# A change to a kernel

A Trainium2 kernel in raw Bass for eight cores. Each change is traced through the code before it is run; then its result is given, and at the end why.

## The inputs

From the reference program:

~~~python
D_MODEL = 1024
BATCH = 4
SEQ = 4096
DEPTH = 1
CTX_LEN = 256
GRID_W = 64
D_ATTN = 512
N_HEADS_A = 8
HEAD_DIM = D_ATTN // N_HEADS_A
D_CONV = D_MODEL - D_ATTN
CONV_WIDTH = 31
NA_ROWS = 8
NA_COLS = 16
Q_BLOCK_COLS = 16
K_BLOCK_COLS = Q_BLOCK_COLS + NA_COLS
D_FF = 2816
FFN_CONV_WIDTH = 3
EPS = 1e-6
ATTN_SCALE = HEAD_DIM ** -0.5
SPLITS = [D_ATTN, 2 * D_ATTN, 3 * D_ATTN, 3 * D_ATTN + D_CONV]
kernel_name = 'hybrid_natten_conformer_dit_layer'
def setup_inputs(seed: int = 0) -> dict:
    key = jax.random.key(seed)
    ks = jax.random.split(key, 20)
    D = D_MODEL
    n_in = 3 * D_ATTN + 2 * D_CONV
    def nrm(k, shape, scale):
        return jax.random.normal(k, shape, jnp.float32) * scale
    return {
        'x': nrm(ks[0], (BATCH, SEQ, D), 1.0),
        'c': nrm(ks[1], (BATCH, D), 1.0),
        'ctx': nrm(ks[2], (BATCH, CTX_LEN, D), 1.0),
        'c_ctx': nrm(ks[3], (D,), 1.0),
        'w_mod': nrm(ks[4], (DEPTH, D, 6 * D), D ** -0.5),
        'b_mod': nrm(ks[5], (DEPTH, 6 * D), 0.02),
        'g_norm1': 1.0 + nrm(ks[6], (DEPTH, D), 0.05),
        'w_in': nrm(ks[7], (DEPTH, D, n_in), D ** -0.5),
        'rpb': nrm(ks[8], (DEPTH, N_HEADS_A, 2 * NA_ROWS - 1, 2 * NA_COLS - 1), 0.5),
        'conv_w': nrm(ks[9], (DEPTH, CONV_WIDTH, D_CONV), CONV_WIDTH ** -0.5),
        'conv_b': nrm(ks[10], (DEPTH, D_CONV), 0.02),
        'ln_g': 1.0 + nrm(ks[11], (DEPTH, D_CONV), 0.05),
        'ln_b': nrm(ks[12], (DEPTH, D_CONV), 0.02),
        'w_out': nrm(ks[13], (DEPTH, D, D), D ** -0.5),
        'g_norm2': 1.0 + nrm(ks[14], (DEPTH, D), 0.05),
        'w_up': nrm(ks[15], (DEPTH, D, 2 * D_FF), D ** -0.5),
        'ffn_conv_w': nrm(ks[16], (DEPTH, FFN_CONV_WIDTH, 2 * D_FF), FFN_CONV_WIDTH ** -0.5),
        'ffn_conv_b': nrm(ks[17], (DEPTH, 2 * D_FF), 0.02),
        'w_down': nrm(ks[18], (DEPTH, D_FF, D), D_FF ** -0.5),
        'g_final': 1.0 + nrm(ks[19], (D,), 0.05),
    }
~~~

## The kernel

This version passes the check below. Parts that the changes do not touch are left out, as marked.

~~~python
import numpy as np
from contextlib import ExitStack
import concourse.bass as bass
import concourse.mybir as mybir
from concourse.bass_utils import run_bass_kernel_spmd
F32 = mybir.dt.float32
BF16 = mybir.dt.bfloat16
AF = mybir.ActivationFunctionType
ALU = mybir.AluOpType
D = 1024
NT = 19
NOWN = 16
NQ = 17
TOK = NT * 128
NQT = NQ * 128
DFF = 2816
NFC = 22
EPS = 1e-6
FF_GROUPS = [3, 3, 4, 4, 4, 4]
GSTART = [sum(FF_GROUPS[:i]) for i in range(6)]
GMAX = 4
FF_BLOCKS = [(0, 410), (410, 410), (820, 410), (1230, 410), (1640, 408)]
NTAB = 7
GROUPS = [(0, 4), (4, 4), (8, 4), (12, 4), (16, 3)]
MODS = (8, 9, 10, 11, 20, 21, 22, 23) + tuple(range(12, 20))
NGATE = 8
CN = 410
CBLOCKS = [(0, 410), (410, 410), (820, 410), (1230, 410), (1640, 409)]
NCB = len(CBLOCKS)
UB = CN + 28
UW = CN + 31
H2W = 2 + NOWN * 128
NFRONT = NT + 2
class Engine:
    def __init__(self, e):
        self.e = e
        self.seen = {}
    def wait_ge(self, sem, count):
        if count > self.seen.get(id(sem), 0):
            self.e.wait_ge(sem, count)
            self.seen[id(sem)] = count
class Region:
    def __init__(self, lo, hi):
        self.cur, self.hi = lo, hi
    def take(self, size):
        off = (self.cur + 31) // 32 * 32
        assert off + size <= self.hi, (off, size, self.hi)
        self.cur = off + size
        return off
def front_tiles(g):
    if g == len(GROUPS):
        return [NT, NT + 1]
    return list(range(GROUPS[g][0], GROUPS[g][0] + GROUPS[g][1]))
def group_of(i):
    return next(g for g in range(len(GROUPS) + 1) if i in front_tiles(g))
def nq_of(g):
    t0, n = GROUPS[g]
    return max(0, min(n * 128, (NQ - t0) * 128))
def u_window(b):
    return CBLOCKS[b][0] - 15, CBLOCKS[b][0] + CBLOCKS[b][1] + 16
def u_pieces(g):
    lo = GROUPS[g][0] * 128
    hi = lo + nq_of(g)
    cuts = [(b, max(lo, u_window(b)[0]), min(hi, u_window(b)[1])) for b in range(NCB)]
    return [(b, a, e - a) for b, a, e in cuts if e > a]
def group_before(b):
    return max(g for g in range(len(GROUPS)) if b in [p[0] for p in u_pieces(g)])
def schedule():
    out = [("norm", 0), ("norm", 1), ("modS",), ("modA",), ("turn", 0), ("norm", 2), ("turn", 1), ("norm", 3), ("turn", 2), ("turn", 3)]
    conv = []
    for g in range(len(GROUPS) + 1):
        nxt = front_tiles(g + 1) if g < len(GROUPS) else []
        prep = [[("norm", nxt[0])]] if nxt else []
        for j, i in enumerate(nxt):
            prep += [[("turn", i)] + [("norm", x) for x in nxt[j + 1:j + 2]]]
        if g == len(GROUPS):
            steps = [("kc", ch) for ch in range(4)] + [("vc", t) for t in range(2)]
        else:
            t0, ntl = GROUPS[g]
            steps = [("k", g, ch) for ch in range(4)]
            if nq_of(g):
                steps += [("q", g, ch) for ch in range(4)] + [("u", g, ch) for ch in range(4)]
            steps += [("v", t0 + j) for j in range(ntl)]
        if g == len(GROUPS):
            out += [("eload", h) for h in range(8)]
        every = max(1, (len(steps) - 1) // max(1, len(prep)))
        for k, step in enumerate(steps):
            if prep and k % every == 0:
                out += prep.pop(0)
            out += [step]
            if g < len(GROUPS) or not (conv and conv[0] and conv[0][0] == "convt"):
                out += [x for x in conv[:1] if x]
                conv = conv[1:]
            if g == len(GROUPS):
                out += [("eexp", 2 * k + i) for i in range(2) if k < 4]
            if step == ("u", 0, 3):
                out += [("w4",)]
            if step[:1] == ("u",) and step[2] == 3:
                for b in [b for b in range(NCB) if group_before(b) == g]:
                    if ("convs", b - 1) in conv:
                        conv.insert(conv.index(("convs", b - 1)), ("uload", b))
                    else:
                        conv = [("uload", b)] + conv + [None] * max(0, 4 - len(conv))
                    conv += [("conv", b, c) for c in range(4)] + [("convs", b), ("convr", b)] + [("convt", b, c) for c in range(4)]
        for p in prep:
            out += p
    out += [x for x in conv if x]
    out += [("modload", 0), ("modload", 1)]
    mods = [("mod", k) for k in range(len(MODS))] + [("modB",)]
    out += [("qk", 0), ("qk", 1)]
    for n in range(NQ * 8):
        if n + 2 < NQ * 8:
# ... lines 113 to 158 left out
def pv_steps(m):
    qt, h = m // 8, m % 8
    return ([("pv", m)] + ([("ynorm", qt, h // 4)] if h in (3, 7) else []) + ([("yfin", qt - 1, 1)] if h == 2 and qt else [])
            + ([("yfin", qt, 0)] if h == 6 else []))
def keys_of(qt):
    kts = list(range(max(0, qt - 2), max(qt + 2, 3) + 1))
    tabs = [(0, 2, 2), (2, 5, 2)] if qt == 0 else [(0, 1, 3), (3, 5, 1)] if qt == 1 else [(0, 0, 5)]
    return kts, len(kts), tabs
def blocks_of_tile(t):
    return [bi for bi, (o0, no) in enumerate(FF_BLOCKS) if o0 < (t + 1) * 128 and o0 + no > t * 128]
def build():
    nc = bass.Bass("TRN2", target_bir_lowering=False)
    def din(name, shape):
        return nc.dram_tensor(name, list(shape), F32, kind="ExternalInput").ap()
# ... lines 173 to 194 left out
    out_d = nc.dram_tensor("out", [NOWN * 128, D], F32, kind="ExternalOutput").ap()
# ... lines 196 to 199 left out
    with ExitStack() as top:
        def sem(name):
            return top.enter_context(nc.semaphore(name))
        def sb(region, name, shape, dt):
            size = int(np.prod(shape[1:])) * (2 if dt == BF16 else 4)
            return nc.alloc_sbuf_tensor_at("sb_" + name, list(shape), dt, offset=region.take(size))
        LO, HI = 16512, 229344
        C_END = LO + 10752
        Y_END = C_END + 34816
        K_END = Y_END + 60768
        XM_END = Y_END + 65536
        H2_END = XM_END + 32800
        W_LO = HI - (3 * GMAX * 2048 + 96)
# ... lines 213 to 244 left out
        modT = sb(r, "modT", [128, 48, 2], F32)
        M_END = (r.cur + 31) // 32 * 32
        win = sb(r, "win", [128, 8, 2560], BF16)
        WIN_END = r.cur
# ... lines 249 to 253 left out
        ub = [sb(r, f"ub{i}", [128, 4, UW], BF16) for i in range(3)]
        U4_LO = r.cur
        u4 = sb(r, "u4", [128, 4, 4, UB], BF16)
# ... lines 257 to 277 left out
        E_END = r.cur
# ... lines 279 to 301 left out
        ssq3 = [sb(r, f"ssq3{i}", [128, 1], F32) for i in range(3)]
        rst3 = [sb(r, f"rst3{i}", [128, 1], F32) for i in range(3)]
        r = Region(C_END, Y_END)
        hid = sb(r, "hid", [128, GMAX, NOWN * 128], BF16)
        gl = [sb(r, f"gl{i}", [128, 412], F32) for i in range(2)]
        vl = [sb(r, f"vl{i}", [128, 412], F32) for i in range(2)]
        sl = [sb(r, f"sl{i}", [128, 412], F32) for i in range(2)]
        PSBIG = top.enter_context(nc.psum_tensor("psbig", [128, 8 * 512], F32))
        PS = [PSBIG[:, i * 512:(i + 1) * 512] for i in range(8)]
        d_c, d_cl, d_id, d_g, d_wout, d_xh, d_gf, d_u4 = [sem(n) for n in ("d_c", "d_cl", "d_id", "d_g", "d_wout", "d_xh", "d_gf", "d_u4")]
        d_bst = [sem(f"d_bst{i}") for i in range(3)]
        d_ws = [sem(f"d_ws{i}") for i in range(2)]
        d_gt = [sem(f"d_gt{i}") for i in range(2)]
        d_wm = [sem(f"d_wm{i}") for i in range(2)]
        d_wk, d_wq, d_wag, d_wv = [sem(n) for n in ("d_wk", "d_wq", "d_wag", "d_wv")]
        d_xt = [sem(f"d_xt{i}") for i in range(2)]
        d_xr = [sem(f"d_xr{i}") for i in range(3)]
        d_upg = [sem(f"d_upg{i}") for i in range(2)]
        d_upv = [sem(f"d_upv{i}") for i in range(2)]
        d_dn = [sem(f"d_dn{i}") for i in range(2)]
        d_out = sem("d_out")
        p_ms, p_mod, p_row, p_tr, p_k, p_q, p_g, p_a, p_v, p_kc, p_vc = [
            sem("p_" + n) for n in ("ms", "mod", "row", "tr", "k", "q", "g", "a", "v", "kc", "vc")]
        p_cv, p_s1, p_s2, p_qk, p_pv, p_fin, p_hx, p_op, p_n2, p_ug, p_uv, p_dn = [
            sem("p_" + n) for n in ("cv", "s1", "s2", "qk", "pv", "fin", "hx", "op", "n2", "ug", "uv", "dn")]
# ... lines 327 to 331 left out
        v_init, v_mod, v_A1, v_A2, v_gt, v_xn, v_hm, v_h, v_k, v_u, v_kc, v_vc = [
            sem("v_" + n) for n in ("init", "mod", "A1", "A2", "gt", "xn", "hm", "h", "k", "u", "kc", "vc")]
# ... lines 334 to 339 left out
        ORDER = schedule()
        NTH = {}
        TOTAL = {}
        for step in ORDER:
# ... lines 344 to 346 left out
        USES = []
        for step in ORDER:
            if step[0] == "u":
                USES += [("gate",) + step[1:], step]
            elif step[0] == "convs":
                USES += [("s1",) + step[1:], ("s2",) + step[1:]]
            elif step[0] in ("k", "q", "v", "kc", "vc"):
                USES.append(step)
        def emptied(use):
            if use[0] == "gate":
                return a_sg, NTH[("u",) + use[1:]]
            if use[0] in ("s1", "s2"):
                return v_ln, LN * use[1] + (1 if use[0] == "s1" else 3)
            return {"k": v_k, "q": a_q, "u": v_u, "v": a_v, "kc": v_kc, "vc": v_vc}[use[0]], NTH[use]
        def proj_bank(use):
            n = USES.index(use)
            return (PS[1 + n % 3],) + (emptied(USES[n - 3]) if n >= 3 else (None, 0))
        CBANK = (0, 4, 5, 7)
        LN = 12
        def tm_done(b, c):
            return LN * b + 4 + 2 * c + 2
        def h_buf(g):
            return hT[(g + 1) % 2]
        def last_read_h(g):
            return p_v, NTH[("v", GROUPS[g][0] + GROUPS[g][1] - 1)]
        AUSES = [step for step in ORDER if step[0] in ("qk", "mod")]
        def att_banks(use):
            n = AUSES.index(use)
            pair = (0, 2, 6)[n % 3]
            if n < 3:
                return pair, None, 0
            kind, k = AUSES[n - 3]
            if kind == "qk":
                return pair, a_ex, k + 1
            return (pair, v_gt, k + 1) if k < NGATE else (pair, v_m2, k - NGATE + 1)
        def down_banks(t):
            return 4 + (2 * t) % 4
        def up_nth(gi, bi):
            return NTH[("up", gi, bi, FF_GROUPS[gi] - 1)]
        TUP = TOTAL["up"]
        N_PART = (len(FF_GROUPS) - 1) * NOWN
        def pe():
            q, T = Engine(nc.tensor), nc.tensor
            def project(use, n, lhs, rhs, done):
                ps, emptied, count = proj_bank(use)
                if emptied is not None:
                    q.wait_ge(emptied, count)
                for kc in range(8):
                    mm = T.matmul(ps[:, 0:n], lhs(kc), rhs(kc), start=(kc == 0), stop=(kc == 7))
                mm.then_inc(done, 1)
            for step in ORDER:
                kind = step[0]
                if kind == "modS":
                    q.wait_ge(a_c, 1)
                    for bank, ks in ((0, range(0, 6)), (5, range(6, 8))):
                        q.wait_ge(d_ws[bank // 5], 16)
                        for ch in range(16):
                            for kc in ks:
                                mm = T.matmul(PS[bank][:, ch * 2:ch * 2 + 2], wmS[:, kc, ch * 128:(ch + 1) * 128], ccb[:, kc, :],
                                              start=(kc == ks[0]), stop=(kc == ks[-1]))
                    mm.then_inc(p_ms, 1)
                elif kind == "mod":
                    k = step[1]
                    w = wm[k % 2]
                    q.wait_ge(d_wm[k % 2], 16 * (k // 2 + 1))
# ... lines 412 to 421 left out
                            for kc in range(8):
                                mm = T.matmul(PS[b0][:, 2 * sub:2 * sub + 2], w[:, kc, sub * 128:(sub + 1) * 128], ccb[:, kc, :],
                                              start=(kc == 0), stop=(kc == 7))
                        mm.then_inc(p_mod, 1)
                elif kind == "turn":
                    i = step[1]
                    q.wait_ge(d_id, 16)
                    q.wait_ge(v_xn, i + 1)
                    q.wait_ge(v_hm, i)
                    tps = PS[6].bitcast(BF16)
                    for kc in range(8):
                        mm = T.transpose(tps[:, kc * 128:(kc + 1) * 128], xn[i % 2][:, kc * 128:(kc + 1) * 128], ident[:])
                    mm.then_inc(p_tr, 1)
                elif kind == "k":
                    g, ch = step[1:]
                    n, h = GROUPS[g][1] * 128, h_buf(g)
                    q.wait_ge(v_h, front_tiles(g)[-1] + 1)
                    q.wait_ge(d_wk, 16)
                    project(step, n, lambda kc: win[:, kc, 512 + ch * 128:640 + ch * 128], lambda kc: h[:, kc, 0:n], p_k)
                elif kind == "q":
                    g, ch = step[1:]
                    n, h = nq_of(g), h_buf(g)
                    q.wait_ge(d_wq, 16)
                    project(step, n, lambda kc: win[:, kc, ch * 128:(ch + 1) * 128], lambda kc: h[:, kc, 0:n], p_q)
                elif kind == "u":
                    g, ch = step[1:]
                    n, h = nq_of(g), h_buf(g)
                    q.wait_ge(d_wag, 16)
                    project(("gate", g, ch), n, lambda kc: win[:, kc, 2048 + ch * 128:2176 + ch * 128], lambda kc: h[:, kc, 0:n], p_g)
                    project(step, n, lambda kc: win[:, kc, 1536 + ch * 128:1664 + ch * 128], lambda kc: h[:, kc, 0:n], p_a)
                elif kind == "v":
                    t = step[1]
                    g = group_of(t)
                    j, h = t - GROUPS[g][0], h_buf(g)
                    q.wait_ge(d_wv, 16)
                    project(step, 512, lambda kc: h[:, kc, j * 128:(j + 1) * 128], lambda kc: win[:, kc, 1024:1536], p_v)
                elif kind == "kc":
                    ch, h = step[1], h_buf(len(GROUPS))
                    q.wait_ge(v_h, NFRONT)
                    project(step, 256, lambda kc: win[:, kc, 512 + ch * 128:640 + ch * 128], lambda kc: h[:, kc, 0:256], p_kc)
                elif kind == "vc":
                    t, h = step[1], h_buf(len(GROUPS))
                    project(step, 512, lambda kc: h[:, kc, t * 128:(t + 1) * 128], lambda kc: win[:, kc, 1024:1536], p_vc)
                elif kind == "conv":
                    b, c = step[1:]
                    n, bank = CBLOCKS[b][1], CBANK[c]
                    q.wait_ge(v_mod, 2)
                    q.wait_ge(v_w4, 1)
                    q.wait_ge(d_u4, 256 * (b + 1))
                    if b >= 1:
                        q.wait_ge(v_ln, tm_done(b - 1, c) - 1)
                    for s in range(8):
                        for j in range(4):
                            mm = T.matmul(PS[bank][32 * j:32 * j + 32, 0:n], w4[:, c * 4 + j, s, :],
                                          u4[:, c, j, 4 * s:4 * s + n], start=(s == 0), stop=(s == 7))
                    mm.then_inc(p_cv, 1)
                elif kind == "convs":
                    b = step[1]
                    n = CBLOCKS[b][1]
                    for use, made, src, done in ((("s1", b), a_cvb, cvb, p_s1), (("s2", b), a_sqb, sqb, p_s2)):
                        ps, sm, count = proj_bank(use)
# ... lines 483 to 487 left out
                elif kind == "qk":
# ... lines 489 to 493 left out
                    if n == 0:
                        q.wait_ge(v_ln, LN * NCB)
                        q.wait_ge(v_vc, 2)
                        q.wait_ge(v_kc, 4)
                        q.wait_ge(v_k, TOTAL["k"])
                        q.wait_ge(a_v, NT)
                        q.wait_ge(a_q, TOTAL["q"])
                        q.wait_ge(v_h, NFRONT)
                    if emptier is not None:
                        q.wait_ge(emptier, count)
# ... lines 504 to 527 left out
                elif kind == "oh":
                    q.wait_ge(v_yT, 2 * NQ)
                    q.wait_ge(a_yc, 4 * NCB)
                    q.wait_ge(g_ws, 32)
                    q.wait_ge(v_A2, 1)
# ... lines 533 to 602 left out
        def act():
            q, A = Engine(nc.scalar), nc.scalar
            q.wait_ge(d_c, 48)
            A.activation(ccb[:], cc[:], AF.Silu).then_inc(a_c, 1)
            A.activation(crep[:], cc[:, :, 0:1].broadcast_to([128, 8, 128]), AF.Silu).then_inc(a_cr, 1)
            for step in ORDER:
                kind = step[0]
                if kind == "norm":
                    i = step[1]
                    q.wait_ge(d_xt[i % 2], 16 * (i // 2 + 1))
                    q.wait_ge(g_ms, i - 1)
                    q.wait_ge(p_tr, i - 1)
                    A.activation(xn[i % 2][:], xt[i % 2][:], AF.Square, accum_out=ssq[i % 2][:]).then_inc(a_ssq, 1)
                elif kind == "eexp":
                    h = step[1]
                    q.wait_ge(v_xn, NFRONT)
                    q.wait_ge(v_u, TOTAL["u"])
                    q.wait_ge(d_u4, 256 * NCB)
                    q.wait_ge(d_bst[h % 3], 16 * (h // 3 + 1))
                    A.activation(Etab[:, h, :, :], bst[h % 3][:], AF.Exp).then_inc(a_etab, 1)
                elif kind == "q":
                    g, ch = step[1:]
                    n, c0 = nq_of(g), GROUPS[g][0] * 128
                    q.wait_ge(p_q, NTH[step])
                    A.mul(qT[:, ch, c0:c0 + n], proj_bank(step)[0][:, 0:n], 0.125).then_inc(a_q, 1)
                elif kind == "u":
                    g, ch = step[1:]
                    n = nq_of(g)
                    q.wait_ge(p_g, NTH[step])
                    q.wait_ge(v_u, NTH[step] - 2)
                    A.activation(sg[ch % 2][:, 0:n], proj_bank(("gate", g, ch))[0][:, 0:n], AF.Tanh, scale=0.5).then_inc(a_sg, 1)
                elif kind == "v":
                    t = step[1]
                    q.wait_ge(v_init, 5)
                    q.wait_ge(p_v, NTH[step])
                    A.copy(vaug[:, t, :].rearrange("p (h e) -> p h e", e=65)[:, :, 0:64],
                           proj_bank(step)[0].rearrange("p (h e) -> p h e", e=64)).then_inc(a_v, 1)
                elif kind == "conv":
                    b, c = step[1:]
                    n, ps = CBLOCKS[b][1], PS[CBANK[c]]
                    q.wait_ge(d_cl, 112)
                    q.wait_ge(p_cv, 4 * b + c + 1)
                    q.wait_ge(p_s1, b)
                    A.activation(cvb[:, c, 0:n], ps[:, 0:n], AF.Identity, bias=cbT[:, c:c + 1]).then_inc(a_cvb, 1)
# ... lines 647 to 714 left out
        def dve():
# ... lines 716 to 718 left out
            V.memset(ones[:], 1.0).then_inc(v_init, 1)
            V.memset(ub[0][:, :, 0:15], 0.0).then_inc(v_init, 1)
            V.memset(vaug[:], 1.0).then_inc(v_init, 1)
            V.memset(vcaug[:], 1.0).then_inc(v_init, 1)
            def finish(t):
                q.wait_ge(g_rst3, t + 1)
                q.wait_ge(d_gf, 16)
                V.scalar_tensor_tensor(xm[:, t, :], xm[:, t, :], rst3[t % 3][:, 0:1], gfb[:], ALU.mult, ALU.mult).then_inc(v_fin, 1)
            for step in ORDER:
                kind = step[0]
                if kind == "modS":
                    q.wait_ge(d_c, 48)
                    q.wait_ge(p_ms, 1)
                    V.tensor_tensor(modT[:, 0:16, :], PS[0][:, 0:32].rearrange("p (c t) -> p c t", t=2),
                                    bmT[:, 0:16].unsqueeze(2).broadcast_to([128, 16, 2]), ALU.add).then_inc(v_mod, 1)
                    q.wait_ge(v_mod, 1)
                    V.tensor_tensor(modT[:, 0:16, :], PS[5][:, 0:32].rearrange("p (c t) -> p c t", t=2), modT[:, 0:16, :],
                                    ALU.add).then_inc(v_mod, 1)
                elif kind == "modA":
                    q.wait_ge(v_mod, 2)
                    V.scalar_tensor_tensor(A1[:], modT[:, 8:16, :], 1.0, g1T[:].unsqueeze(2).broadcast_to([128, 8, 2]),
                                           ALU.add, ALU.mult).then_inc(v_A1, 1)
                    V.tensor_copy(SH1[:], modT[:, 0:8, :]).then_inc(v_mod, 1)
                elif kind == "w4":
                    q.wait_ge(d_cl, 112)
                    q.wait_ge(d_g, 16)
                    V.tensor_tensor(w4[:].rearrange("p a s n -> p (a s) n"), id4[:].unsqueeze(1).broadcast_to([128, 128, 32]),
                                    cwT[:].rearrange("p a s -> p (a s)").unsqueeze(2).broadcast_to([128, 128, 32]),
# ... lines 747 to 753 left out
                elif kind == "mod":
# ... lines 755 to 757 left out
                    V.tensor_tensor(modT[:, ch:ch + 2, :], PS[att_banks(step)[0]][:, 0:4].rearrange("p (c t) -> p c t", t=2),
                                    bmT[:, ch:ch + 2].unsqueeze(2).broadcast_to([128, 2, 2]), ALU.add).then_inc(v_m2, 1)
                elif kind == "modB":
                    q.wait_ge(v_m2, len(MODS) - NGATE)
                    V.tensor_copy(SH2[:], modT[:, 24:32, 0]).then_inc(v_mod, 1)
                    V.scalar_tensor_tensor(A2[:], modT[:, 32:40, 0], 1.0, g2T[:], ALU.add, ALU.mult).then_inc(v_A2, 1)
                elif kind == "norm":
                    i = step[1]
                    q.wait_ge(g_rst, i + 1)
                    V.tensor_scalar(xn[i % 2][:], xt[i % 2][:], rst[i % 2][:, 0:1], None, ALU.mult).then_inc(v_xn, 1)
                elif kind == "turn":
                    i = step[1]
                    g = group_of(i)
                    var, j = (0, i - front_tiles(g)[0]) if i < NT else (1, i - NT)
                    hv = h_buf(g)[:, :, j * 128:(j + 1) * 128]
                    q.wait_ge(v_A1, 1)
                    q.wait_ge(p_tr, i + 1)
                    if g >= 2:
                        q.wait_ge(*last_read_h(g - 2))
                    V.tensor_tensor(hv, PS[6].bitcast(BF16)[:, 0:1024].rearrange("p (c t) -> p c t", t=128),
                                    A1[:, :, var:var + 1].broadcast_to([128, 8, 128]), ALU.mult).then_inc(v_hm, 1)
                    q.wait_ge(v_hm, i + 1)
                    V.tensor_tensor(hv, hv, SH1[:, :, var:var + 1].broadcast_to([128, 8, 128]), ALU.add).then_inc(v_h, 1)
                elif kind == "k":
                    g, ch = step[1:]
                    n, c0 = GROUPS[g][1] * 128, GROUPS[g][0] * 128
                    q.wait_ge(p_k, NTH[step])
                    V.tensor_copy(kT[:, ch, c0:c0 + n], proj_bank(step)[0][:, 0:n]).then_inc(v_k, 1)
                elif kind == "u":
                    g, ch = step[1:]
                    n, c0 = nq_of(g), GROUPS[g][0] * 128
                    q.wait_ge(p_a, NTH[step])
                    q.wait_ge(a_sg, NTH[step])
                    q.wait_ge(v_init, 4)
                    pieces = u_pieces(g)
                    for b, a, m in pieces:
                        if b >= 3:
                            q.wait_ge(d_u4, 256 * (b - 2))
                        o = a - u_window(b)[0]
                        op = V.scalar_tensor_tensor(ub[b % 3][:, ch, o:o + m], sg[ch % 2][:, a - c0:a - c0 + m], 1.0,
                                                    proj_bank(step)[0][:, a - c0:a - c0 + m], ALU.add, ALU.mult)
                    op.then_inc(v_u, 1)
                elif kind == "kc":
                    ch = step[1]
                    q.wait_ge(p_kc, ch + 1)
                    V.tensor_copy(kcT[:, ch, :], proj_bank(step)[0][:, 0:256]).then_inc(v_kc, 1)
                elif kind == "vc":
                    t = step[1]
# ... lines 806 to 809 left out
                elif kind == "convs":
                    b = step[1]
                    n, s0 = CBLOCKS[b][1], LN * b
                    q.wait_ge(p_s1, b + 1)
                    V.tensor_scalar(mean[:, 0:n], proj_bank(("s1", b))[0][:, 0:n], 1.0 / 512, None, ALU.mult).then_inc(v_ln, 1)
                    q.wait_ge(v_ln, s0 + 1)
                    V.tensor_tensor(rsd[:, 0:n], mean[:, 0:n], mean[:, 0:n], ALU.mult).then_inc(v_ln, 1)
# ... lines 817 to 857 left out
                elif kind == "oh":
                    q.wait_ge(p_fin, 2 * NQ)
                    V.memset(h2T[:, :, 0:1], 0.0).then_inc(v_h20, 1)
                    q.wait_ge(d_xh, 16)
                    for half in range(2):
                        q.wait_ge(p_hx, half + 1)
# ... lines 864 to 876 left out
                elif kind == "n2c" and step[1] >= 1:
# ... lines 878 to 883 left out
                    q.wait_ge(v_hm2, i)
                    V.tensor_tensor(hv, hv, SH2[:].unsqueeze(2).broadcast_to([128, 8, 128]), ALU.add).then_inc(v_h2, 1)
                elif kind == "dscale":
                    gi, i = step[1:]
# ... lines 888 to 904 left out
                elif kind == "down":
                    gi, t = step[1:]
                    b0 = down_banks(t) * 512
                    q.wait_ge(p_dn, NTH[step])
                    V.tensor_tensor(xm[:, t, :], PSBIG[:, b0:b0 + 1024], xm[:, t, :], ALU.add).then_inc(v_dn, 1)
                    if gi + 1 == len(FF_GROUPS) and t >= 2:
# ... lines 911 to 914 left out
        def pool():
            q, G = Engine(nc.gpsimd), nc.gpsimd
            def rstd3(t):
                q.wait_ge(a_ssq3, t + 1)
                q.wait_ge(v_fin, t - 2)
                G.tensor_scalar(rst3[t % 3][:], ssq3[t % 3][:], 1.0 / D, EPS, ALU.mult, ALU.add).then_inc(g_ms3, 1)
                q.wait_ge(g_ms3, t + 1)
                G.tensor_tensor(rst3[t % 3][:], rst3[t % 3][:], mhalf[:], ALU.pow).then_inc(g_rst3, 1)
            G.dma_start(out=ident[:], in_=ident_d).then_inc(d_id, 16)
            G.dma_start(out=id4[:], in_=id4_d).then_inc(d_g, 16)
            for i, (k0, k1) in enumerate(((0, 6), (6, 8))):
                G.dma_start(out=wmS[:, k0:k1, :], in_=wmod_v[:, k0:k1, 0:2 * D]).then_inc(d_ws[i], 16)
            for n0, n1, landed in ((512, 1024, d_wk), (0, 512, d_wq), (1536, 2560, d_wag), (1024, 1536, d_wv)):
                G.dma_start(out=win[:, :, n0:n1], in_=win_v[:, :, n0:n1]).then_inc(landed, 16)
            q.wait_ge(v_init, 1)
            for step in ORDER:
                kind = step[0]
                if kind == "norm":
                    i = step[1]
                    q.wait_ge(a_ssq, i + 1)
                    q.wait_ge(v_xn, i - 1)
                    G.tensor_scalar(rst[i % 2][:], ssq[i % 2][:], 1.0 / D, EPS, ALU.mult, ALU.add).then_inc(g_ms, 1)
                    q.wait_ge(g_ms, i + 1)
                    G.tensor_tensor(rst[i % 2][:], rst[i % 2][:], mhalf[:], ALU.pow).then_inc(g_rst, 1)
                elif kind == "modload":
                    k = step[1]
                    b = MODS[k]
                    if k < 2:
                        q.wait_ge(p_vc, 2)
                    elif k - 2 < NGATE:
                        q.wait_ge(p_row, k - 1)
                    else:
                        q.wait_ge(p_mod, k - 1 - NGATE)
                    G.dma_start(out=wm[k % 2][:], in_=wmod_v[:, :, b * 256:(b + 1) * 256]).then_inc(d_wm[k % 2], 16)
                elif kind == "wload":
                    q.wait_ge(a_etab, 8)
                    for i in range(2):
                        G.dma_start(out=wout[:, i * 4:(i + 1) * 4, :], in_=wout_v[:, i * 4:(i + 1) * 4, :]).then_inc(d_wout, 16)
                elif kind == "wscale":
                    kc, o = step[1] // 4, (step[1] % 4) * 256
                    q.wait_ge(d_wout, 32)
                    q.wait_ge(v_gt, 4)
                    G.tensor_tensor(wout[:, kc, o:o + 256], wout[:, kc, o:o + 256], gt1b[:, o:o + 256], ALU.mult).then_inc(g_ws, 1)
                elif kind == "load":
                    gi = step[1]
                    j0, n, s = GSTART[gi], FF_GROUPS[gi], gi % 2
                    if gi == 0:
                        q.wait_ge(v_ln, LN * NCB)
                        q.wait_ge(a_yc, 4 * NCB)
                    elif gi == 1:
                        q.wait_ge(p_n2, 17)
                        q.wait_ge(p_op, NOWN)
                    else:
                        q.wait_ge(p_uv, NTH[("up", gi - 2, 4, FF_GROUPS[gi - 2] - 1)])
                    G.dma_start(out=wupg[s][:, :, 0:n * 128], in_=wup_v[:, :, j0 * 128:(j0 + n) * 128]).then_inc(d_upg[s], 16)
                    G.dma_start(out=wupv[s][:, :, 0:n * 128], in_=wup_v[:, :, DFF + j0 * 128:DFF + (j0 + n) * 128]).then_inc(d_upv[s], 16)
                    if gi >= 2:
                        q.wait_ge(p_dn, NTH[("down", gi - 2, NOWN - 1)])
                    G.dma_start(out=wdn[s][:, 0:n, :],
                                in_=wdn_d[j0 * 128:(j0 + n) * 128, :].rearrange("(c p) n -> p c n", p=128)).then_inc(d_dn[s], 16)
                elif kind == "up":
# ... lines 976 to 983 left out
                    if gi >= 1:
                        q.wait_ge(p_dn, NTH[("down", gi - 1, min((o0 + no - 1) // 128, NOWN - 1))])
                    else:
                        q.wait_ge(p_op, NOWN)
# ... lines 988 to 994 left out
        def sp():
            q, S = Engine(nc.sync), nc.sync
            def store(t):
                q.wait_ge(v_fin, t + 1)
                S.dma_start(out=out_d[t * 128:(t + 1) * 128, :], in_=xm[:, t, :]).then_inc(d_out, 16)
            for dst, src in ((cc, c_d), (bmT, bmodT_d), (g1T, g1T_d)):
                S.dma_start(out=dst[:], in_=src).then_inc(d_c, 16)
            for step in ORDER:
                kind = step[0]
                if kind == "norm":
                    i = step[1]
                    src = x_d[i * 128:(i + 1) * 128, :] if i < NT else ctx_d[(i - NT) * 128:(i - NT + 1) * 128, :]
                    q.wait_ge(v_xn, i - 1)
                    S.dma_start(out=xt[i % 2][:], in_=src).then_inc(d_xt[i % 2], 16)
                elif kind == "modA":
                    for dst, src in ((cwT, cw_d), (cbT, cb_d), (lngT, lng_d), (lnbT, lnb_d), (g2T, g2T_d), (fcw, fcw_d), (fcb, fcb_d)):
                        S.dma_start(out=dst[:], in_=src).then_inc(d_cl, 16)
                elif kind == "w4":
                    for n, dst in enumerate((gt1b, gt2b)):
                        S.dma_start(out=dst[:], in_=bmodG_d[n * D:(n + 1) * D].partition_broadcast(128)).then_inc(d_gt[n], 16)
                elif kind == "uload":
                    b = step[1]
                    w = CBLOCKS[b][1] + 28
                    q.wait_ge(p_ms, 1)
                    q.wait_ge(v_u, NTH[("u", group_before(b), 3)])
                    q.wait_ge(p_cv, 4 * b)
                    for j in range(4):
                        for sh in range(4):
                            S.dma_start(out=u4[32 * sh:32 * sh + 32, :, j, 0:w],
                                        in_=ub[b % 3][32 * j:32 * j + 32, :, sh:sh + w]).then_inc(d_u4, 16)
                elif kind == "eload":
                    h = step[1]
                    q.wait_ge(v_xn, NFRONT)
                    q.wait_ge(p_tr, NFRONT)
                    q.wait_ge(a_etab, h - 2)
                    S.dma_start(out=bst[h % 3][:], in_=btab_d[:, h, :, :]).then_inc(d_bst[h % 3], 16)
                elif kind == "oh":
                    q.wait_ge(p_fin, 2 * NQ)
                    S.dma_start(out=xh[:], in_=x_d[2048:2049, :]).then_inc(d_xh, 16)
                elif kind == "op":
                    t = step[1]
                    q.wait_ge(v_ln, LN * NCB)
                    q.wait_ge(a_yc, 4 * NCB)
                    q.wait_ge(v_xm, t - 2)
                    S.dma_start(out=xr[t % 3][:], in_=x_d[t * 128:(t + 1) * 128, :]).then_inc(d_xr[t % 3], 16)
                elif kind == "up" and step[1:] == (0, 0, 0):
                    q.wait_ge(p_op, NOWN)
                    q.wait_ge(p_n2, 17)
                    S.dma_start(out=gfb[:], in_=gfin_d.partition_broadcast(128)).then_inc(d_gf, 16)
                elif kind == "down" and step[1] + 1 == len(FF_GROUPS) and step[2] >= 2:
                    store(step[2] - 2)
# ... lines 1046 to 1055 left out
def _bias_tables(rpb, half):
    H = rpb.shape[0]
    ext = np.concatenate([rpb.reshape(H, -1), np.full((H, 1), -30000.0, np.float32)], axis=1)
    MASK = 15 * 31
# ... lines 1060 to 1062 left out
    for ti, (qt, kt) in enumerate(specs):
# ... lines 1064 to 1073 left out
        KR, R = np.meshgrid(krg, rg, indexing="ij")
        KC, C = np.meshgrid(kcg, cg, indexing="ij")
        RS = np.broadcast_to(rs[None, :], KR.shape)
        CS = np.broadcast_to(cs[None, :], KR.shape)
# ... lines 1078 to 1083 left out
def _colT(v, n):
    return np.ascontiguousarray(v.reshape(n, 128).T)
def make_in_maps(x, c, ctx, c_ctx, w_mod, b_mod, g_norm1, w_in, rpb, conv_w, conv_b, ln_g, ln_b,
# ... lines 1087 to 1090 left out
    shared = {
# ... lines 1092 to 1099 left out
        "ident4": np.ascontiguousarray(np.tile(0.5 * np.eye(32, dtype=f), (4, 1))),
    }
    for core in range(8):
# ... lines 1103 to 1117 left out
_NC_CACHE = {}
# ... lines 1119 to 1125 left out
    for core in range(8):
# ... lines 1127 to 1134 left out
~~~

## The check

Each version is built for the chip and then run in the instruction-level simulator with its race detector on. The run must end, and the outputs must be finite and agree with the reference within bounds. A version can fail by a data race, a semaphore race, a deadlock, NaN or inf, wrong values, a read of memory that it has not written, or a refusal by the build. The simulator fills memory that was never written with NaN and refuses most reads of bytes that still belong to an earlier tile.

## Change 1, to the kernel above

~~~diff
--- before.py
+++ after.py
@@ -65,22 +65,25 @@
     return [(b, a, e - a) for b, a, e in cuts if e > a]
 def group_before(b):
     return max(g for g in range(len(GROUPS)) if b in [p[0] for p in u_pieces(g)])
+def normed(i):
+    return [("norm", i)] + ([("xload", i + 2)] if i + 2 < NFRONT else [])
 def schedule():
-    out = [("norm", 0), ("norm", 1), ("modS",), ("modA",), ("turn", 0), ("norm", 2), ("turn", 1), ("norm", 3), ("turn", 2), ("turn", 3)]
+    out = [("xload", 0), ("xload", 1)] + normed(0) + normed(1) + [("modS",), ("modA",), ("turn", 0)] + normed(2) + [("turn", 1)] + normed(3)
+    out += [("turn", 2), ("turn", 3)]
     conv = []
     for g in range(len(GROUPS) + 1):
         nxt = front_tiles(g + 1) if g < len(GROUPS) else []
-        prep = [[("norm", nxt[0])]] if nxt else []
+        prep = [normed(nxt[0])] if nxt else []
         for j, i in enumerate(nxt):
-            prep += [[("turn", i)] + [("norm", x) for x in nxt[j + 1:j + 2]]]
+            prep += [[("turn", i)] + [x for t in nxt[j + 1:j + 2] for x in normed(t)]]
         if g == len(GROUPS):
             steps = [("kc", ch) for ch in range(4)] + [("vc", t) for t in range(2)]
         else:
             t0, ntl = GROUPS[g]
-            steps = [("k", g, ch) for ch in range(4)]
-            if nq_of(g):
-                steps += [("q", g, ch) for ch in range(4)] + [("u", g, ch) for ch in range(4)]
-            steps += [("v", t0 + j) for j in range(ntl)]
+            ks = [("k", g, ch) for ch in range(4)]
+            qs = [("q", g, ch) for ch in range(4)] if nq_of(g) else []
+            us = [("u", g, ch) for ch in range(4)] if nq_of(g) else []
+            steps = (ks + qs + us if g < 2 else us + ks + qs) + [("v", t0 + j) for j in range(ntl)]
         if g == len(GROUPS):
             out += [("eload", h) for h in range(8)]
         every = max(1, (len(steps) - 1) // max(1, len(prep)))
@@ -97,10 +100,12 @@
                 out += [("w4",)]
             if step[:1] == ("u",) and step[2] == 3:
                 for b in [b for b in range(NCB) if group_before(b) == g]:
+                    loads = [("uload", b, 0), ("uload", b, 2)]
                     if ("convs", b - 1) in conv:
-                        conv.insert(conv.index(("convs", b - 1)), ("uload", b))
+                        at = conv.index(("convs", b - 1))
+                        conv[at:at] = loads
                     else:
-                        conv = [("uload", b)] + conv + [None] * max(0, 4 - len(conv))
+                        conv = loads + conv + [None] * max(0, 6 - len(conv))
                     conv += [("conv", b, c) for c in range(4)] + [("convs", b), ("convr", b)] + [("convt", b, c) for c in range(4)]
         for p in prep:
             out += p
@@ -308,7 +313,7 @@
         sl = [sb(r, f"sl{i}", [128, 412], F32) for i in range(2)]
         PSBIG = top.enter_context(nc.psum_tensor("psbig", [128, 8 * 512], F32))
         PS = [PSBIG[:, i * 512:(i + 1) * 512] for i in range(8)]
-        d_c, d_cl, d_id, d_g, d_wout, d_xh, d_gf, d_u4 = [sem(n) for n in ("d_c", "d_cl", "d_id", "d_g", "d_wout", "d_xh", "d_gf", "d_u4")]
+        d_c, d_cl, d_id, d_g, d_wout, d_xh, d_gf, d_u4, d_u4g = [sem(n) for n in ("d_c", "d_cl", "d_id", "d_g", "d_wout", "d_xh", "d_gf", "d_u4", "d_u4g")]
         d_bst = [sem(f"d_bst{i}") for i in range(3)]
         d_ws = [sem(f"d_ws{i}") for i in range(2)]
         d_gt = [sem(f"d_gt{i}") for i in range(2)]
@@ -360,8 +365,8 @@
             return {"k": v_k, "q": a_q, "u": v_u, "v": a_v, "kc": v_kc, "vc": v_vc}[use[0]], NTH[use]
         def proj_bank(use):
             n = USES.index(use)
-            return (PS[1 + n % 3],) + (emptied(USES[n - 3]) if n >= 3 else (None, 0))
-        CBANK = (0, 4, 5, 7)
+            return (PS[n % 3],) + (emptied(USES[n - 3]) if n >= 3 else (None, 0))
+        CBANK = (4, 5, 6, 7)
         LN = 12
         def tm_done(b, c):
             return LN * b + 4 + 2 * c + 2
@@ -385,6 +390,13 @@
             return NTH[("up", gi, bi, FF_GROUPS[gi] - 1)]
         TUP = TOTAL["up"]
         N_PART = (len(FF_GROUPS) - 1) * NOWN
+        def uload(q, E, b, j, landed):
+            w = CBLOCKS[b][1] + 28
+            q.wait_ge(p_ms, 1)
+            q.wait_ge(v_u, NTH[("u", group_before(b), 3)])
+            q.wait_ge(p_cv, 4 * b)
+            for sh in range(4):
+                E.dma_start(out=u4[32 * sh:32 * sh + 32, :, j, 0:w], in_=ub[b % 3][32 * j:32 * j + 32, :, sh:sh + w]).then_inc(landed, 16)
         def pe():
             q, T = Engine(nc.tensor), nc.tensor
             def project(use, n, lhs, rhs, done):
@@ -398,8 +410,8 @@
                 kind = step[0]
                 if kind == "modS":
                     q.wait_ge(a_c, 1)
-                    for bank, ks in ((0, range(0, 6)), (5, range(6, 8))):
-                        q.wait_ge(d_ws[bank // 5], 16)
+                    for bank, ks in ((0, range(0, 6)), (4, range(6, 8))):
+                        q.wait_ge(d_ws[bank // 4], 16)
                         for ch in range(16):
                             for kc in ks:
                                 mm = T.matmul(PS[bank][:, ch * 2:ch * 2 + 2], wmS[:, kc, ch * 128:(ch + 1) * 128], ccb[:, kc, :],
@@ -428,7 +440,7 @@
                     q.wait_ge(d_id, 16)
                     q.wait_ge(v_xn, i + 1)
                     q.wait_ge(v_hm, i)
-                    tps = PS[6].bitcast(BF16)
+                    tps = PS[3].bitcast(BF16)
                     for kc in range(8):
                         mm = T.transpose(tps[:, kc * 128:(kc + 1) * 128], xn[i % 2][:, kc * 128:(kc + 1) * 128], ident[:])
                     mm.then_inc(p_tr, 1)
@@ -446,6 +458,7 @@
                 elif kind == "u":
                     g, ch = step[1:]
                     n, h = nq_of(g), h_buf(g)
+                    q.wait_ge(v_h, front_tiles(g)[-1] + 1)
                     q.wait_ge(d_wag, 16)
                     project(("gate", g, ch), n, lambda kc: win[:, kc, 2048 + ch * 128:2176 + ch * 128], lambda kc: h[:, kc, 0:n], p_g)
                     project(step, n, lambda kc: win[:, kc, 1536 + ch * 128:1664 + ch * 128], lambda kc: h[:, kc, 0:n], p_a)
@@ -467,7 +480,8 @@
                     n, bank = CBLOCKS[b][1], CBANK[c]
                     q.wait_ge(v_mod, 2)
                     q.wait_ge(v_w4, 1)
-                    q.wait_ge(d_u4, 256 * (b + 1))
+                    q.wait_ge(d_u4, 128 * (b + 1))
+                    q.wait_ge(d_u4g, 128 * (b + 1))
                     if b >= 1:
                         q.wait_ge(v_ln, tm_done(b - 1, c) - 1)
                     for s in range(8):
@@ -617,7 +631,8 @@
                     h = step[1]
                     q.wait_ge(v_xn, NFRONT)
                     q.wait_ge(v_u, TOTAL["u"])
-                    q.wait_ge(d_u4, 256 * NCB)
+                    q.wait_ge(d_u4, 128 * NCB)
+                    q.wait_ge(d_u4g, 128 * NCB)
                     q.wait_ge(d_bst[h % 3], 16 * (h // 3 + 1))
                     A.activation(Etab[:, h, :, :], bst[h % 3][:], AF.Exp).then_inc(a_etab, 1)
                 elif kind == "q":
@@ -732,7 +747,7 @@
                     V.tensor_tensor(modT[:, 0:16, :], PS[0][:, 0:32].rearrange("p (c t) -> p c t", t=2),
                                     bmT[:, 0:16].unsqueeze(2).broadcast_to([128, 16, 2]), ALU.add).then_inc(v_mod, 1)
                     q.wait_ge(v_mod, 1)
-                    V.tensor_tensor(modT[:, 0:16, :], PS[5][:, 0:32].rearrange("p (c t) -> p c t", t=2), modT[:, 0:16, :],
+                    V.tensor_tensor(modT[:, 0:16, :], PS[4][:, 0:32].rearrange("p (c t) -> p c t", t=2), modT[:, 0:16, :],
                                     ALU.add).then_inc(v_mod, 1)
                 elif kind == "modA":
                     q.wait_ge(v_mod, 2)
@@ -774,7 +789,7 @@
                     q.wait_ge(p_tr, i + 1)
                     if g >= 2:
                         q.wait_ge(*last_read_h(g - 2))
-                    V.tensor_tensor(hv, PS[6].bitcast(BF16)[:, 0:1024].rearrange("p (c t) -> p c t", t=128),
+                    V.tensor_tensor(hv, PS[3].bitcast(BF16)[:, 0:1024].rearrange("p (c t) -> p c t", t=128),
                                     A1[:, :, var:var + 1].broadcast_to([128, 8, 128]), ALU.mult).then_inc(v_hm, 1)
                     q.wait_ge(v_hm, i + 1)
                     V.tensor_tensor(hv, hv, SH1[:, :, var:var + 1].broadcast_to([128, 8, 128]), ALU.add).then_inc(v_h, 1)
@@ -792,7 +807,8 @@
                     pieces = u_pieces(g)
                     for b, a, m in pieces:
                         if b >= 3:
-                            q.wait_ge(d_u4, 256 * (b - 2))
+                            q.wait_ge(d_u4, 128 * (b - 2))
+                            q.wait_ge(d_u4g, 128 * (b - 2))
                         o = a - u_window(b)[0]
                         op = V.scalar_tensor_tensor(ub[b % 3][:, ch, o:o + m], sg[ch % 2][:, a - c0:a - c0 + m], 1.0,
                                                     proj_bank(step)[0][:, a - c0:a - c0 + m], ALU.add, ALU.mult)
@@ -936,6 +952,8 @@
                     G.tensor_scalar(rst[i % 2][:], ssq[i % 2][:], 1.0 / D, EPS, ALU.mult, ALU.add).then_inc(g_ms, 1)
                     q.wait_ge(g_ms, i + 1)
                     G.tensor_tensor(rst[i % 2][:], rst[i % 2][:], mhalf[:], ALU.pow).then_inc(g_rst, 1)
+                elif kind == "uload":
+                    uload(q, G, step[1], step[2] + 1, d_u4g)
                 elif kind == "modload":
                     k = step[1]
                     b = MODS[k]
@@ -1001,7 +1019,7 @@
                 S.dma_start(out=dst[:], in_=src).then_inc(d_c, 16)
             for step in ORDER:
                 kind = step[0]
-                if kind == "norm":
+                if kind == "xload":
                     i = step[1]
                     src = x_d[i * 128:(i + 1) * 128, :] if i < NT else ctx_d[(i - NT) * 128:(i - NT + 1) * 128, :]
                     q.wait_ge(v_xn, i - 1)
@@ -1013,15 +1031,7 @@
                     for n, dst in enumerate((gt1b, gt2b)):
                         S.dma_start(out=dst[:], in_=bmodG_d[n * D:(n + 1) * D].partition_broadcast(128)).then_inc(d_gt[n], 16)
                 elif kind == "uload":
-                    b = step[1]
-                    w = CBLOCKS[b][1] + 28
-                    q.wait_ge(p_ms, 1)
-                    q.wait_ge(v_u, NTH[("u", group_before(b), 3)])
-                    q.wait_ge(p_cv, 4 * b)
-                    for j in range(4):
-                        for sh in range(4):
-                            S.dma_start(out=u4[32 * sh:32 * sh + 32, :, j, 0:w],
-                                        in_=ub[b % 3][32 * j:32 * j + 32, :, sh:sh + w]).then_inc(d_u4, 16)
+                    uload(q, S, step[1], step[2], d_u4)
                 elif kind == "eload":
                     h = step[1]
                     q.wait_ge(v_xn, NFRONT)
~~~

### Trace

1. The diff, hunk by hunk.
- `schedule`: new `("xload", i)` steps. For g >= 2 the `u` steps come before `k` and `q`. `("uload", b)` becomes `("uload", b, 0)` and `("uload", b, 2)`, and the padding goes from 4 to 6.
- Semaphore `d_u4g` is added.
- `proj_bank` moves from banks 1-3 to 0-2; `CBANK` becomes (4, 5, 6, 7).
- `uload(q, E, b, j, landed)` becomes a helper.
- `modS` uses banks 0 and 4 on PE and DVE; `turn` moves from bank 6 to 3.
- `u` on PE gains a wait on `v_h`.
- Waits on `d_u4` become 128-unit waits on `d_u4` and `d_u4g` in conv, eexp and DVE `u`.
- Pool gains `uload`; SP's `norm` load becomes `xload`.

2. Is each x tile loaded once, in time? `normed(i)` emits norm i, then xload i+2 while i+2 < 21. With xload 0 and 1 up front, tiles 0..20 come in order. SP waits `v_xn >= i-1`: xload 2 waits 1, xload 20 waits 19. The value i-1 means DVE norm i-2 is done, the last reader of `xt[i%2]`. ACT's Square reads it earlier, and DVE's norm follows it through `a_ssq` and `g_rst`. Each wait names a norm earlier in ORDER, so SP cannot wait on something behind itself. `d_xt[i%2]` still gains 16 per tile, and the norms' counts match.

3. Does PE write bank 0 over the unread `modS` result? `proj_bank` for n = 0 returns `PS[0]` with no emptier, so the first `k` projection has no bank wait. Its own wait is `q.wait_ge(v_h, 4)`. DVE's turn 0 waits `v_A1 >= 1`, and the A1 instruction waits `v_mod >= 2`, the increments of the reads of banks 0 and 4. The multiply increments `v_hm`, which the `v_h` add waits for. The chain from bank 0's read to the first write is carried by semaphores. Uses 1 and 2 take fresh banks 1 and 2.

4. Bank 4: PE `conv` waits `v_mod >= 2`, after DVE's second read. `d_ws[bank // 4]` gives 0 for bank 0 and 1 for bank 4, matching the two weight loads. In `modS` each column pair finishes its kc loop before the next starts, so clearing a bank's written-bits harms no open sum, as the Trainium skill's PSUM page describes.

5. Does bank 3 collide? It holds only transposes while projections use 0-2 and convs use 4-7. PE's turn i waits `v_hm >= i`, so DVE has read the previous tile. The 1024 bf16 columns are 2048 bytes, one bank exactly.

6. Conv banks: conv(b, c) for b >= 1 waits `tm_done(b-1, c) - 1`, indexed by c and not bank, so bank 6 for c = 2 inherits the same guard. Part of the ACT and DVE convt code is left out; the printed conv readers index through `CBANK`.

7. Attention takes pairs 0, 2, 6 unguarded for its first three uses. The first qk waits `v_ln` 60, `v_vc` 2, `v_kc` 4, all of `v_k`, `a_v`, `a_q`, and `v_h` 21. Banks 0-2 are drained by those emptiers, gate and `u` uses through the later projections' own waits. Bank 3 is covered by `v_h`, banks 6 and 7 by `v_ln`.

8. The schedule by hand. Windows -15..426, 395..836, 805..1246, 1215..1656, 1625..2065 give `group_before` = 0, 1, 2, 3, 4.
- g = 0: inserted after index 11; indices 12-15 emit two loads and two Nones.
- g = 1: four Nones, conv 0 at 4-7, convs 0, convr 0, convt 0 and 1, then both uload 1s at 12 and 13.
- g = 2: Nones at 0-3; at index 3 `convs 1` is listed, so the loads go after conv(1, 3). Indices 4-15 emit conv 1, uload 2, convs 1, convr 1, four convt.
- g = 3: conv 2 at 0-3, uload 3, block 2's rest, conv 3.
- g = 4 has 15 steps: block 3's rest, uload 4, four Nones, conv 4 channels 0-2. The rest follows in the context group and the tail.
Every uload b follows conv b-1, and conv b follows convt b-1.

9. Can Pool hang at uload? It waits `p_ms`, `v_u` of group b's fourth channel and `p_cv >= 4*b`. All producers stand earlier in ORDER, including the Pool norms that feed them. Pool's later norm work is needed only by later steps.

10. Are all four j loaded? SP takes j = 0 and 2, Pool 1 and 3. Each semaphore gets 2 * 4 * 16 = 128 per block. Conv b waits 128*(b+1) on both; the last is 640, the total.

11. Could a later load's early increments satisfy an earlier wait? The DMA page of the Trainium skill warns of that for a shared semaphore. Block b+1's loads on either queue wait `p_cv >= 4*(b+1)`, and conv b waited for both full counts. Two blocks are never in flight on one semaphore.

12. Ring reuse of `ub`: u(2, ch) writes b = 3 into `ub[0]` after 128 on both; u(3, ch) writes b = 4 into `ub[1]` after 256 on both. Those loads stand in groups 0 and 1. eexp waits 640 on both. Pool's DMA is a bf16 copy between SBUF tensors, legal from that queue.

13. `u` first for g >= 2: does it read unfinished h? The new wait is `v_h >= front_tiles(g)[-1] + 1`, 12 for g = 2 and 19 for g = 4. `k` keeps its own wait, `q` follows it, and `v` stays last, so `last_read_h` still names the final reader. `USES` is rebuilt from ORDER and `NTH` from the same steps; emptiers refer to earlier uses.

14. Is some wait on the old 256-unit count left in unprinted lines? Those lines cannot be judged; every printed one is changed.

15. No fault was found. The riskiest new access is the first `k` matmul into bank 0, which has no bank wait; `q.wait_ge(v_h, front_tiles(g)[-1] + 1)`, through `v_A1` and `v_mod`, closes it. The forecast is that the run ends with right values; the remaining doubt lies in the omitted lines.

Verdict before the run: it passes the check (chance of passing: 86 in 100).

### Result

The version passed the check. It also gave the right result on a Trainium2 chip.

## Why change 1 passed

A near version failed with a data race:

~~~text
RaceCondition: Single-core race (core 0)
READ(sb_hT1_97) without proper synchronization with prior op WRITE(sb_hT1_97) which is DVE instruction #79, but this READ is only synchronized with DVE instructions through #77.
Prior Instruction I-10073 : DVE TensorTensor out=[dt.bfloat16@sb_hT1_97_set+384:[[4096, 128], [512, 8], [1, 128]]] in=[dt.bfloat16@sb_hT1_97_set+384:[[4096, 128], [512, 8], [1, 128]], dt.float32@sb_SH1_46_set:[[16, 128], [2, 8], [0, 128]]] op=AluOpType.add  update:S[v_h]++1
[cut]
~~~

From that version to this one:

~~~diff
--- before.py
+++ after.py
@@ -459,4 +459,5 @@
                     g, ch = step[1:]
                     n, h = nq_of(g), h_buf(g)
+                    q.wait_ge(v_h, front_tiles(g)[-1] + 1)
                     q.wait_ge(d_wag, 16)
                     project(("gate", g, ch), n, lambda kc: win[:, kc, 2048 + ch * 128:2176 + ch * 128], lambda kc: h[:, kc, 0:n], p_g)
~~~

The delicate place is the new order `us + ks + qs` for g >= 2. The rule comes from the code: h is usable only after DVE's second turn instruction, the SH1 add that ends in `.then_inc(v_h, 1)`, and PE must wait for that count before the first projection that reads the group.

Earlier, `k` opened every group, and its `q.wait_ge(v_h, front_tiles(g)[-1] + 1)` also covered `q`, `u` and `v` behind it on PE. With `u` first, that wait comes too late. The same line added to `u` restores it: group 2 waits for 12, group 4 for 19.

The near version lacks exactly that line. Its message names a DVE add on `sb_hT1_97` at offset 384, which is tile slot 3, as the write that the read is not ordered after. `h_buf(g)` gives `hT[1]` for even g, group 4 has only three tiles, and group 0 keeps `k` first, so the writer is tile 11's add for group 2. The reader is cut from the message, but the one added line acts only on PE's `u` steps and is new only for g >= 2, so the first unordered read is the gate matmul of `("u", 2, 0)`. PE's other waits there do not cover the add: turn 11 needs only `v_hm` 11, and the first gate's bank emptier is `a_v`.

The trace in hindsight. The forecast was right. Step 13 decided it, with the correct counts 12 and 19. Step 15 ranks bank 0 as the riskiest access; the near run points instead to the `u` read of step 13.

Step 8 is false in one place: it gives the group-4 order as "block 3's rest, uload 4, four Nones". `("convs", 3)` is emitted at index 0, so the loads go to the front after index 3: both uload 4s at 4 and 5, then `convt` 3's channels 2 and 3 at 6 and 7, Nones at 8 to 11, conv 4 channels 0 to 2 at 12 to 14. Its conclusion still holds.

Steps 6 and 14 rested partly on left-out lines; the pass settles both doubts for this check.

To carry over. When projection steps are reordered on one engine queue, check that whichever step now reads the shared buffer first carries the wait on its final writer, since a later step's wait no longer covers it.
